# A change to a kernel

A Trainium2 kernel in Tile for eight cores. Each change is traced through the code before it is run; then its result is given, and at the end why.

## The inputs

From the reference program:

~~~python
D_MODEL = 1024
BATCH = 1
SEQ = 256
DEPTH = 2
N_MIXERS = 2
N_LAYERS_A = (DEPTH + 1) // 2
N_LAYERS_B = DEPTH // 2
A_HEADS = 16
A_HEAD_DIM = D_MODEL // A_HEADS
A_GROUPS = ((128, 1), (512, 4), (2048, 16))
A_N_GROUPS = len(A_GROUPS)
A_PAD = A_GROUPS[-1][0]
Q_BLOCK = 128
B_INNER = 2 * D_MODEL
B_HEADS = 4
B_HEAD_DIM = B_INNER // B_HEADS
B_CONV = 4
B_QKV_BLOCK = 4
B_CHUNK = 128
D_FF = 4 * D_MODEL
PLE_DIM = 256
EPS = 1e-6
NEG_INF = -1e30
kernel_name = 'hybrid_dilated_attn_mlstm_trunk'
_first_inputs = setup_float32
~~~

The reference program's inputs, by name, type and shape, before any split over the cores:

~~~text
x: bfloat16 [1, 256, 1024]
p: bfloat16 [2, 1, 256, 256]
a_norm: bfloat16 [1, 1024]
a_w_qkv: bfloat16 [1, 1024, 9216]
a_q_gain: bfloat16 [1, 3, 64]
a_k_gain: bfloat16 [1, 3, 64]
a_w_o: bfloat16 [1, 1024, 1024]
b_norm: bfloat16 [1, 1024]
b_w_up: bfloat16 [1, 1024, 4096]
b_conv_w: bfloat16 [1, 4, 2048]
b_conv_b: bfloat16 [1, 2048]
b_w_q: bfloat16 [1, 512, 4, 4]
b_w_k: bfloat16 [1, 512, 4, 4]
b_w_v: bfloat16 [1, 512, 4, 4]
b_w_gate: bfloat16 [1, 6144, 8]
b_b_gate: bfloat16 [1, 8]
b_h_gain: bfloat16 [1, 2048]
b_skip: bfloat16 [1, 2048]
b_w_down: bfloat16 [1, 2048, 1024]
mlp_norm: bfloat16 [2, 1024]
mlp_w1: bfloat16 [2, 1024, 4096]
mlp_w2: bfloat16 [2, 4096, 1024]
ple_norm: bfloat16 [2, 1024]
ple_w_gate: bfloat16 [2, 1024, 1024]
ple_w_proj: bfloat16 [2, 256, 1024]
~~~

## The kernel

This version passes the check below.

~~~python
import numpy as np
import ml_dtypes
import concourse.bass as bass
from concourse import mybir
from concourse.libnrt import PhysicalAddress
from concourse.replica_groups import get_dma_mask_from_physical, logical_to_physical_core_id
from concourse.dve_ops import TENSOR_TENSOR_REDUCE, TENSOR_TENSOR_REDUCE_ADD_MIN
ALL = ("core_a", "core_b", "hbm")
PAIR = ("core_a", "core_b")
G = [list(range(8))]
EPS = 1e-6
DUMP = None
def input_shard_spec():
    return {
        "mlp_w1": (None, None, ALL),
        "mlp_w2": (None, ALL, None),
        "b_conv_w": (None, None, PAIR),
        "b_conv_b": (None, PAIR),
        "b_h_gain": (None, ALL),
        "b_skip": (None, ALL),
        "b_w_q": (None, PAIR, None, None),
        "b_w_k": (None, PAIR, None, None),
        "b_w_v": (None, PAIR, None, None),
    }
def _consts():
    p = np.arange(128)
    def tt(b):
        return 4 * (p // 2) + 2 * b + p % 2
    BIG = 1e30
    def block(bq, bk, window, dil):
        d = tt(bq)[:, None] - tt(bk)[None, :]
        ok = (d >= 0) & (d <= window) & (d % dil == 0)
        return np.where(ok, d, BIG)
    dist = np.concatenate(
        [
            block(0, 1, 128, 1),
            block(0, 0, 128, 1),
            block(0, 0, 512, 4),
            block(0, 0, 2048, 16),
            block(1, 0, 128, 1),
        ],
        axis=1,
    )
    causal = np.where(p[None, :] >= p[:, None], 0.0, BIG)
    causal = np.concatenate([causal, np.zeros((128, 128))], axis=1)
    blk = (p[:, None] // 4 == np.arange(32)[None, :]).astype(np.float32)
    cb = np.concatenate([dist, causal, blk], axis=1).astype(ml_dtypes.bfloat16)
    cc = np.zeros((8, 128, 4), np.float32)
    for c in range(8):
        for j in range(2):
            h = 2 * c + j
            cc[c, :, j] = -8.0 * 2.0 ** (-8.0 * (h + 1) / 16)
        g = np.arange(64) % 8
        cc[c, :64, 2] = g == c // 2
        cc[c, :64, 3] = g == 4 + c // 2
    return cb, cc
def kernel(tc, ins, outs):
    E = mybir.EngineType
    with tc.tile_pool(name="sb", bufs=1) as wp, tc.tile_pool(
        name="ps", bufs=7, space=bass.MemoryType.PSUM
    ) as pp, tc.tile_pool(name="pw", bufs=1, space=bass.MemoryType.PSUM) as wpp, tc.manual_schedule(engines={E.PE, E.Activation, E.DVE, E.Pool, E.SP}):
        _body(tc, ins, outs, wp, pp, wpp)
TAGS = dict(
    qkT="t4a", h16="t4c", dw="t4c", xr="t4d", BD="t4d",
    sc00="t2a", sc01="t2b", sc10="t2c", sc11="t2d", pc2="t2a", pc3="t2b", pz="t2c", sgz="t2d",
    bias="t5", xmp="t5", qk="t6", xc="t6", vb="t2g", xo="t2g",
    Wd1="WQ", WQ="WQ", Wo="Wo", Wd0="Wo", wg0="wg", wg1="wg", w1_0="w1", w1_1="w1", w2_0="w2", w2_1="w2",
    wpj0="wpj", wpj1="wpj", pr0="pr", pr1="pr", hT0_m0="hT0", hT0_b="hT0", hT0_m1="hT0", hT1_m0="hT1", hT1_b="hT1", hT1_m1="hT1", fin0="t4b", fin1="t4a", a0="a", a1="a",
    x5="xg_m0", pps1="pps0", x5p="x2p", VA="VR", VR="VR",
    junk="jk", junk2="jk2", jk="jk", PT="jk2",
    P00="t1a", l1="t1a", P01="t1b", lf="t1b", P10="t1c", F="t1c", P11="t1d", bs="t1d",
    pts00="t1e", Nm="t1e", pts01="t1f", mt="t1f", v="t15", ar="t15",
)
def _body(tc, ins, outs, wp, pp, wpp):
    nc = tc.nc
    bf, f16, f32, f32r = mybir.dt.bfloat16, mybir.dt.float16, mybir.dt.float32, mybir.dt.float32r
    A = mybir.ActivationFunctionType
    O = mybir.AluOpType
    act, dve, pe, pool, sp = nc.scalar, nc.vector, nc.tensor, nc.gpsimd, nc.sync
    out = outs[0]
    SYNC = mybir.DependencyInfo(mybir.DependencyClass.Sync, mybir.DependencyReason.DATA)
    def dump(name, ap):
        if DUMP is not None:
            DUMP(tc, name, ap)
    cb_np, cc_np = _consts()
    cb_d = nc.inline_tensor(cb_np, name="c_b")
    cc_d = nc.inline_tensor(cc_np, name="c_c")
    def sb(name, shape, dt):
        return wp.tile(shape, dt, name=name, tag=TAGS.get(name, name))
    def bank(shape, dt=f32):
        return pp.tile(shape, dt, name="bank", tag="b")
    def load(dst, src, after=None):
        i = sp.dma_start(out=dst, in_=src)
        if after is not None:
            tc.add_manual_dep(i.ins, after.ins.name, SYNC, reason="bulk gate")
        return i
    act.preload_act_table_set("natural_log_exp_and_others")
    xr = sb("xr", [128, 2, 1024], bf)
    xv = ins["x"][0].rearrange("(u b e) d -> b u e d", b=2, e=2)
    VA = sb("VA", [1, 1024], bf)
    load(xr[:, 0, :], xv[0])
    load(VA[:], ins["a_norm"][:, :])
    load(xr[:, 1, :], xv[1])
    pid = sp.snap(sp.partition_id())
    wqkv = ins["a_w_qkv"][0].rearrange("(k p) (g w n) -> g w p k n", p=128, g=3, w=3)
    WQt = sb("WQ", [128, 9, 8, 128], bf)
    WQ = {}
    order = [(0, 0), (0, 1), (1, 0), (1, 1), (2, 0), (2, 1), (0, 2), (1, 2), (2, 2)]
    def load_wqkv(gw):
        g, w = gw
        t = WQt[:, g * 3 + w, :, :]
        load(t, wqkv[g, w][:, :, bass.ds(pid * 128, 128)])
        WQ[gw] = t
    load_wqkv(order[0])
    QG = sb("QG", [6, 64], bf)
    load(QG[0:3, :], ins["a_q_gain"][0])
    load(QG[3:6, :], ins["a_k_gain"][0])
    for gw in order[1:6]:
        load_wqkv(gw)
    cb = sb("cb", [128, 928], bf)
    load(cb[:], cb_d[:, :])
    cc = sb("cc", [128, 4], f32)
    load(cc[:], cc_d[bass.ds(pid, 1), :, :].rearrange("a p n -> (a p) n"))
    for gw in order[6:]:
        load_wqkv(gw)
    xo = sb("xo", [32, 1024], bf)
    load(xo[:], ins["x"][0][bass.ds(pid * 32, 32), :])
    VR = sb("VR", [5, 1024], bf)
    load(VR[0:2, :], ins["mlp_norm"][:, :])
    load(VR[2:4, :], ins["ple_norm"][:, :])
    load(VR[4:5, :], ins["b_norm"][:, :])
    Wo = sb("Wo", [128, 8, 1024], bf)
    wov = ins["a_w_o"][0].rearrange("(k p) n -> p k n", p=128)
    for j in range(4):
        load(Wo[:, 2 * j : 2 * j + 2, :], wov[:, 2 * j : 2 * j + 2, :])
    pr0 = sb("pr0", [32, 256], bf)
    load(pr0[:], ins["p"][0, 0][bass.ds(pid * 32, 32), :])
    dist = cb[:, 0:640]
    causal = cb[:, 640:896]
    blkm = cb[:, 896:928]
    onesb = sb("onesb", [128, 256], bf)
    pool.memset(onesb[:], 1.0)
    identb_ = sb("identb", [128, 128], bf)
    pool.affine_select(
        out=identb_[:], in_=onesb[:, 0:128], pattern=[[-1, 128]], compare_op=O.is_equal, fill=0.0, base=0, channel_multiplier=1
    )
    identb = identb_[:]
    onesf = sb("onesf", [128, 256], f32)
    pool.memset(onesf[:], 1.0)
    blk1f = sb("blk1f", [128, 128], f32)
    pool.memset(blk1f[:], 0.0)
    pool.memset(blk1f[0:64, 0:64], 1.0)
    pool.memset(blk1f[64:128, 64:128], 1.0)
    epst = sb("epst", [128, 1], f32)
    pool.memset(epst[:], EPS)
    eps64 = sb("eps64", [128, 1], f32)
    pool.memset(eps64[:], EPS / 4096)
    lneps = sb("lneps", [128, 1], f32)
    pool.memset(lneps[:], float(np.log(512 * EPS)))
    ident16 = sb("ident16", [128, 128], f16)
    pool.tensor_copy(ident16[:], identb)
    ident64 = sb("ident64", [128, 128], f16)
    pool.tensor_scalar_mul(ident64[:], identb, 64.0)
    blk1 = sb("blk1", [128, 128], f32r)
    dve.tensor_copy(blk1[:], blk1f[:])
    bias = sb("bias", [128, 2, 640], f32)
    wbank = wpp.tile([128, 256], f32, name="wbank")
    def warm(n):
        for _ in range(n):
            pe.matmul(wbank[:, 0:256], identb, onesb[:], start=True, stop=True)
    ppid = pool.snap(pool.partition_id())
    spar = pool.snap(ppid % 2)
    poth = pool.snap(256 - spar * 256)
    pown = pool.snap(spar * 256)
    CV = sb("CV", [4, 256], bf)
    HS = sb("HS", [2, 256], bf)
    junk = sb("junk", [128, 1024], bf)
    junk2 = sb("junk2", [128, 1024], bf)
    ms = sb("ms", [128, 2], f32)
    r64 = sb("r64", [128, 2], f32)
    dgx = sb("dgx", [128, 2, 128], f16)
    warm(9)
    gvp = bank([128, 8, 2], bf)
    for k in range(8):
        pe.transpose(gvp[:, k, 0:1], VA[:, k * 128 : k * 128 + 128], identb[0:1, 0:1])
    ga = sb("ga", [128, 8], f32)
    dve.tensor_scalar(ga[:], gvp[:, :, 0], 1.0 / 64, None, O.mult)
    act.activation(junk[:], xr[:, 0, :], A.Square, accum_out=ms[:, 0:1])
    dve.custom_op(
        TENSOR_TENSOR_REDUCE, out=junk2[:], in0=xr[:, 1, :], in1=xr[:, 1, :], s0=0.0, s1=1.0, accum_out=ms[:, 1:2]
    )
    xT = [bank([128, 2, 256]) for _ in range(4)]
    for b in range(2):
        act.activation(r64[:, b : b + 1], ms[:, b : b + 1], A.Ln, scale=1.0 / (1024 * 4096), bias=eps64[:])
        act.activation(r64[:, b : b + 1], r64[:, b : b + 1], A.Exp, scale=-0.5)
        act.activation(dgx[:, b, :], identb, A.Copy, scale=r64[:, b : b + 1])
        warm(2 - b)
        for k in range(8):
            pe.matmul(
                xT[k // 2][:, k % 2, b * 128 : b * 128 + 128],
                xr[:, b, k * 128 : k * 128 + 128],
                dgx[:, b, :],
                start=True,
                stop=True,
                skip_group_check=True,
            )
    h16 = sb("h16", [128, 8, 256], f16)
    KO = (0, 2, 1, 3, 4, 6, 5, 7)
    for k in KO:
        if k // 2 % 2 == 0:
            act.activation(h16[:, k, :], xT[k // 2][:, k % 2, :], A.Copy, scale=ga[:, k : k + 1])
        else:
            dve.tensor_scalar_mul(h16[:, k, :], xT[k // 2][:, k % 2, :], ga[:, k : k + 1])
    qk = sb("qk", [128, 2, 3, 256], f32r)
    qg = sb("qg", [128, 6], f32)
    PS, sqs, sqi = {}, {}, []
    def proj(i, mid):
        g, w = order[i]
        PS[i] = bank([128, 2, 256])
        for n, k in enumerate(KO):
            if n == 6:
                mid()
            pe.matmul(PS[i][:, 0, :], WQ[g, w][:, k, :], h16[:, k, :], start=(n == 0), stop=(n == 7), skip_group_check=True)
    def sq_of(i):
        sqs[i] = sb("sq%d" % (i % 2), [128, 256], f32r)
        sqi.append(act.activation(sqs[i][:], PS[i][:, 0, :], A.Square, scale=0.125))
    def ss_of(i):
        pe.matmul(PS[i][:, 1, :], blk1[:], sqs[i][:], start=True, stop=True, skip_group_check=True)
    def qk_of(i):
        g, w = order[i]
        rs = sb("rs%d" % (i % 2), [128, 256], f32)
        act.activation(rs[:], PS[i][:, 1, :], A.Ln, bias=epst[:])
        act.activation(rs[:], rs[:], A.Exp, scale=-0.5)
        dve.scalar_tensor_tensor(
            qk[:, w, g, :], PS[i][:, 0, :], qg[:, w * 3 + g : w * 3 + g + 1], rs[:], O.mult, O.mult
        )
    def gains():
        qgp = bank([128, 8], bf)
        for j in range(2):
            pe.transpose(qgp[j * 64 : j * 64 + 64, 0:6], QG[:], identb[0:6, 0:6])
        dve.tensor_copy(qg[:], qgp[:, 0:6])
    for i in range(6):
        proj(i, (lambda: ss_of(i - 1)) if i else (lambda: None))
        sq_of(i)
        if i:
            qk_of(i - 1)
        if i == 4:
            for j in range(2):
                dve.tensor_scalar_mul(bias[:, j, :], dist, cc[:, j : j + 1])
        if i == 0:
            gains()
        if i == 3:
            g_l = sqi[-1]
    og = sb("og", [128, 8, 32], f16)
    og_cm = tc.collective(replica_groups=G, shared_outs=[og[:]], sems=1)
    og_cc = og_cm.__enter__()
    first = []
    def sld(out, in_):
        i = pool.dma_start(out=out, in_=in_)
        if not first:
            tc.add_manual_dep(i.ins, g_l.ins.name, SYNC, reason="small loads gate")
            first.append(i)
    CB = sb("CB", [1, 256], bf)
    BW = sb("BW", [128, 3, 4, 4], bf)
    WG = sb("WG", [128, 3, 2, 8], bf)
    BG = sb("BG", [8, 1], bf)
    for j, n in enumerate(("b_w_q", "b_w_k", "b_w_v")):
        wv = ins[n][0].rearrange("b j k -> (b j) k")
        sld(out=BW[:, j, 0:2, :], in_=wv[bass.ds(pown, 256), :].rearrange("(c p) k -> p c k", p=128))
        sld(out=BW[:, j, 2:4, :], in_=wv[bass.ds(poth, 256), :].rearrange("(c p) k -> p c k", p=128))
    for j in range(3):
        sld(
            out=WG[:, j, :, :],
            in_=ins["b_w_gate"][0][bass.ds(ppid * 256 + 2048 * j, 256), :].rearrange("(c p) g -> p c g", p=128),
        )
    sld(out=BG[:], in_=ins["b_b_gate"].rearrange("a g -> g a"))
    sld(out=CB[:, 0:256], in_=ins["b_conv_b"][:, bass.ds(pown, 256)])
    sld(out=CV[:], in_=ins["b_conv_w"][0][:, bass.ds(pown, 256)])
    sld(out=HS[0:1, :], in_=ins["b_h_gain"][:, :])
    sld(out=HS[1:2, :], in_=ins["b_skip"][:, :])
    def bd(j, c):
        return BD[:, j, c, :, :].rearrange("p n k -> p (n k)")
    blocks = {0: [(0, 1), (0, 0), (1, 0), (2, 0)], 1: [(0, 1), (1, 1), (2, 1), (0, 0)]}
    units = [(0, 0), (1, 0), (0, 1), (1, 1)]
    S = {u: bank([128, 512]) for u in units}
    vp = bank([128, 2, 128])
    def scores(gs, us):
        for h, b in us:
            for j, (g, kb) in enumerate(blocks[b]):
                if g in gs:
                    i_ = pe.matmul(
                        S[h, b][:, j * 128 : j * 128 + 128],
                        qk[h * 64 : h * 64 + 64, 0, g, b * 128 : b * 128 + 128],
                        qk[h * 64 : h * 64 + 64, 1, g, kb * 128 : kb * 128 + 128],
                        start=True,
                        stop=True,
                    )
        return i_
    v = sb("v", [128, 2, 3, 128], f16)
    def vproj(g):
        for b in range(2):
            for k in range(8):
                d_ = vp[:, b, :] if g == 0 else vp2[:, b, g - 1, :]
                pe.matmul(d_, h16[:, k, b * 128 : b * 128 + 128], WQ[g, 2][:, k, :], start=(k == 0), stop=(k == 7))
    g_s = scores((0,), units[0:2])
    ss_of(5)
    qk_of(5)
    scores((0,), units[2:4])
    scores((1,), units)
    vproj(0)
    act.copy(v[:, :, 0, :], vp[:])
    scores((2,), units)
    vp2 = bank([128, 2, 2, 128])
    vproj(1)
    vproj(2)
    P, dgr = {}, {}
    mn = {u: sb("mn%d%d" % u, [128, 1], f32) for u in units}
    dn = {u: sb("dn%d%d" % u, [128, 1], f32) for u in units}
    rd = {u: sb("rd%d%d" % u, [128, 1], f32) for u in units}
    sc = {u: sb("sc%d%d" % u, [128, 512], f32) for u in units}
    def smax(u):
        h, b = u
        dve.custom_op(
            TENSOR_TENSOR_REDUCE_ADD_MIN,
            out=sc[u][:],
            in0=S[u][:],
            in1=bias[:, h, b * 128 : b * 128 + 512],
            s0=3.0e38,
            s1=-0.125,
            accum_out=mn[u][:],
        )
        P[u] = sb("P%d%d" % u, [128, 512], f16)
        act.activation(P[u][:], sc[u][:], A.Exp, scale=-1.0, bias=mn[u][:], accum_out=dn[u][:])
    def rdg(u, eng):
        dve.reciprocal(rd[u][:], dn[u][:])
        dgr[u] = sb("dg%d%d" % u, [128, 128], f16)
        eng.tensor_scalar_mul(dgr[u][:], ident16[:], rd[u][:])
    PTS = {}
    def ptr(u, eng):
        pt = bank([128, 512])
        for j in range(4):
            pe.matmul(pt[:, j * 128 : j * 128 + 128], P[u][:, j * 128 : j * 128 + 128], dgr[u][:], start=True, stop=True)
        PTS[u] = sb("pts%d%d" % u, [128, 512], f16)
        if eng is act:
            act.copy(PTS[u][:], pt[:])
        else:
            dve.tensor_copy(PTS[u][:], pt[:])
    oT = [bank([128, 128]) for b in range(2)]
    osb = sb("osb", [128, 256], f16)
    def pv(u):
        h, b = u
        for j, (g, kb) in enumerate(blocks[b]):
            pe.matmul(
                oT[b][h * 64 : h * 64 + 64, :],
                v[:, kb, g, h * 64 : h * 64 + 64],
                PTS[u][:, j * 128 : j * 128 + 128],
                start=(j == 0),
                stop=(j == 3),
            )
    def o_out(b):
        return dve.tensor_copy(
            osb[:].rearrange("p (u b e) -> p b u e", b=2, e=2)[:, b], oT[b][:].rearrange("p (u e) -> p u e", e=2)
        )
    smax(units[0])
    smax(units[1])
    smax(units[2])
    rdg(units[0], dve)
    smax(units[3])
    rdg(units[1], dve)
    ptr(units[0], dve)
    xsm = bank([128, 480], bf)
    xop = xsm[:, 0:256].rearrange("p (k t) -> p k t", k=8)
    for k in range(8):
        pe.transpose(xop[:, k, :], xo[:, k * 128 : k * 128 + 128], identb[0:32, 0:32])
    gvp = xsm[:, 256:304].rearrange("p (k t) -> p k t", k=8)
    for k in range(8):
        pe.transpose(gvp[:, k, 0:5], VR[:, k * 128 : k * 128 + 128], identb[0:5, 0:5])
    rdg(units[2], dve)
    act.copy(v[:, :, 1:3, :], vp2[:])
    rdg(units[3], dve)
    ptr(units[1], act)
    ptr(units[2], dve)
    pv(units[0])
    ptr(units[3], act)
    pv(units[1])
    o_out(0)
    pv(units[2])
    pv(units[3])
    g_q = o_out(1)
    x0 = sb("x0", [128, 256], bf)
    act.copy(x0[:], xop.rearrange("p k t -> p (k t)"))
    gv = sb("gv", [128, 8, 5], f32)
    act.copy(gv[:], gvp[:, :, 0:5])
    dump("osb", osb[:])
    n = og_cc.remote_dma_broadcast_einops(og[:], osb[:], remote_sem=og_cc.sems[0], rearrange="R p (S t) -> S p R t")
    og_cc.wait_inc(og_cc.sems[0], n, acquire=[og[:]])
    og_cm.__exit__(None, None, None)
    BD = sb("BD", [128, 3, 4, 32, 4], bf)
    for j in range(3):
        for c in range(4):
            dve.tensor_tensor(
                BD[:, j, c, :, :],
                BW[:, j, c, :].unsqueeze(1).broadcast_to([128, 32, 4]),
                blkm.unsqueeze(2).broadcast_to([128, 32, 4]),
                O.mult,
            )
    def bc_k(ap, n=4):
        return ap.unsqueeze(1).broadcast_to([128, n, 32])
    def v3(ap, k=4):
        return ap.rearrange("p (k t) -> p k t", k=k)
    def H(h):
        return slice(h * 128, h * 128 + 128)
    def proj32(W, rhs_of, nk, dst, h, start=True):
        W = W if isinstance(W, list) else [W]
        first = None
        for m in range(4):
            mm = 4 * h + m
            for k in range(nk):
                i = pe.matmul(
                    dst[:, m * 32 : m * 32 + 32],
                    W[k // 8][:, k % 8, mm * 128 : mm * 128 + 128],
                    rhs_of(k),
                    start=(start and k == 0),
                    stop=(k == nk - 1),
                    skip_group_check=not start,
                )
                first = first or i
        return first
    def resid(dst, parts, h):
        for n, t in enumerate(parts):
            pe.matmul(dst, identb, t[:, H(h)], start=(n == 0), stop=False, skip_group_check=True)
    def hilo(dst, src, h):
        dve.tensor_copy(dst[0][:, H(h)], src)
        return dve.tensor_tensor(dst[1][:, H(h)], src, dst[0][:, H(h)], O.subtract)
    def hl(name):
        return [sb(name + "h", [128, 256], bf), sb(name + "l", [128, 256], bf)]
    class Norm:
        def __init__(self, gi, tag, dt):
            self.gi, self.tag = gi, tag
            self.sq = sb("sq_" + tag, [128, 256], bf)
            self.xg = sb("xg_" + tag, [128, 256], dt)
        def square(self, x, h, eng=None):
            if eng is dve:
                dve.tensor_tensor(self.sq[:, H(h)], x, x, O.mult)
            else:
                act.activation(self.sq[:, H(h)], x, A.Square)
        def gained(self, x, h):
            g = gv[:, 4 * h : 4 * h + 4, self.gi].unsqueeze(2).broadcast_to([128, 4, 32])
            return dve.tensor_tensor(v3(self.xg[:, H(h)]), v3(x), g, O.mult)
        def ln(self, pad=0):
            m = bank([128, 32])
            for k in range(8):
                if k == 4:
                    warm(pad)
                pe.matmul(m[:], onesb[:, 0:128], self.sq[:, k * 32 : k * 32 + 32], start=(k == 0), stop=(k == 7))
            l = sb("ln_" + self.tag, [128, 32], f32)
            act.activation(l[:], m[:], A.Ln, scale=1.0 / 1024, bias=epst[:])
            return l
        def r(self, l, scale=-0.5):
            r = sb("r_" + self.tag, [128, 32], f32)
            act.activation(r[:], l[:], A.Exp, scale=scale)
            return r
        def h(self, r, scale):
            h = sb("h_" + self.tag, [128, 256], f16)
            for j in range(2):
                self.last = dve.scalar_tensor_tensor(
                    v3(h[:, H(j)]), v3(self.xg[:, H(j)]), scale, bc_k(r[:]), O.mult, O.mult
                )
            return h
    def gather(h, tag, dt):
        hT = [sb("hT%d_" % j + tag, [128, 8, 128], dt) for j in range(2)]
        with tc.collective(replica_groups=G, shared_outs=[hT[0][:], hT[1][:]], sems=2) as cc_:
            ns = []
            for j in range(2):
                src = h(j) if callable(h) else h[:, H(j)]
                ns.append(cc_.remote_dma_broadcast_einops(hT[j][:], src, remote_sem=cc_.sems[j], repeat="R p f -> S p R f"))
            for j in range(2):
                cc_.wait_inc(cc_.sems[j], ns[j], acquire=[hT[j][:]])
        return hT
    def tok(hT, k):
        return hT[k // 4][:, :, (k % 4) * 32 : (k % 4) * 32 + 32]
    def mlp_up(i, hT, w1, dt, mid=None):
        a = sb("a%d" % i, [128, 4, 256], dt)
        first = None
        ub = [bank([128, 256]) for f in range(4)]
        for kh in range(2):
            if kh and mid:
                mid()
            for f in range(4):
                for k in range(4 * kh, 4 * kh + 4):
                    m = pe.matmul(
                        ub[f][:].rearrange("p (r t) -> p r t", r=8),
                        w1[:, k, f * 128 : f * 128 + 128],
                        tok(hT, k),
                        start=(k == 0),
                        stop=(k == 7),
                    )
                    first = first or m
                if kh:
                    rl = sb("rl%d" % f, [128, 256], dt)
                    act.activation(rl[:], ub[f][:], A.Relu)
                    dve.tensor_tensor(a[:, f, :], rl[:], rl[:], O.mult)
        return a, first
    def mlp_down(i, a, w2, dt, mid=None):
        ys = [sb("ys%d" % q, [128, 8, 64], dt) for q in range(4)]
        yr = [sb("yr%d" % q, [128, 8, 64], dt) for q in range(4)]
        with tc.collective(replica_groups=G, shared_outs=[t[:] for t in yr], sems=4) as cc_:
            y = [bank([128, 2, 256]) for _ in range(3)]
            y3 = [bank([128, 256]) for _ in range(2)]
            def part(q, fs):
                for m in range(2):
                    for f in fs:
                        pe.matmul(
                            y[q][:, m, :] if q < 3 else y3[m][:],
                            w2[f][:, (2 * q + m) * 128 : (2 * q + m) * 128 + 128],
                            a[:, f, :],
                            start=(f == 0 and (m == 0 or q == 3)),
                            stop=(f == 3),
                            skip_group_check=True,
                        )
            part(0, (0, 1, 2))
            part(1, (0, 1, 2))
            ns = []
            for q in range(4):
                part(q, (3,) if q < 2 else range(4))
                d_ = ys[q][:].rearrange("p s (m t) -> p s m t", m=2)
                if q < 3:
                    s_ = y[q][:].rearrange("p m (s t) -> p s m t", s=8)
                    dve.tensor_copy(d_, s_) if q != 1 else act.copy(d_, s_)
                else:
                    dve.tensor_copy(d_[:, :, 0, :], y3[0][:].rearrange("p (s t) -> p s t", s=8))
                    last = act.copy(d_[:, :, 1, :], y3[1][:].rearrange("p (s t) -> p s t", s=8))
                if q == 1 and mid:
                    mid()
                ns.append(
                    cc_.remote_dma_broadcast_einops(
                        yr[q][:], ys[q][:], remote_sem=cc_.sems[q], rearrange="R p S f -> S p R f"
                    )
                )
            for q in range(4):
                cc_.wait_inc(cc_.sems[q], ns[q], acquire=[yr[q][:]])
        return yr, last
    def fold(s, yr, idm, h, start):
        first = None
        for q in range(2):
            for r in range(8):
                i = pe.matmul(
                    s[:, q * 64 : q * 64 + 64],
                    idm,
                    yr[2 * h + q][:, r, :],
                    start=(start and q + r == 0),
                    stop=(r == 7),
                    skip_group_check=True,
                )
                first = first or i
        return first
    def zproj(W, x, z, mid=None):
        for kh in range(2):
            if kh and mid:
                mid()
            for mm in range(8):
                for k in range(4 * kh, 4 * kh + 4):
                    pe.matmul(
                        z[mm // 4][:, (mm % 4) * 32 : (mm % 4) * 32 + 32],
                        W[:, k, mm * 128 : mm * 128 + 128],
                        x[:, k * 32 : k * 32 + 32],
                        start=(k == 0 and mm % 4 == 0),
                        stop=(k == 7),
                        skip_group_check=True,
                    )
    def ple_in(i, pr):
        tp = bank([128, 2, 32], bf)
        for k in range(2):
            pe.transpose(tp[:, k, :], pr[:, k * 128 : k * 128 + 128], identb[0:32, 0:32])
        pT = sb("pT%d" % i, [128, 2, 32], bf)
        dve.tensor_copy(pT[:], tp[:])
        return pT
    def ple_proj(wpj, pT):
        pj = [bank([128, 128]) for _ in range(2)]
        for h in range(2):
            proj32(wpj, lambda k: pT[:, k, :], 2, pj[h], h)
        return pj
    def load_w1(i, after):
        w1 = sb("w1_%d" % i, [128, 8, 512], bf)
        load(w1[:], ins["mlp_w1"][i].rearrange("(k p) n -> p k n", p=128), after)
        return w1
    def load_w2(i, after):
        t = sb("w2_%d" % i, [128, 4, 1024], bf)
        v_ = ins["mlp_w2"][i].rearrange("(k p) n -> p k n", p=128)
        for f in range(0, 4, 2):
            load(t[:, f : f + 2, :], v_[:, f : f + 2, :], after)
        return [t[:, f, :] for f in range(4)]
    def load_wg(i, t, js, after):
        v_ = ins["ple_w_gate"][i].rearrange("(k p) n -> p k n", p=128)
        for j in js:
            load(t[:, :, j * 256 : j * 256 + 256], v_[:, :, j * 256 : j * 256 + 256], after)
    def load_wpj(i, after):
        wpj = sb("wpj%d" % i, [128, 2, 1024], bf)
        v_ = ins["ple_w_proj"][i].rearrange("(k p) n -> p k n", p=128)
        for h in range(2):
            load(wpj[:, :, h * 512 : h * 512 + 512], v_[:, :, h * 512 : h * 512 + 512], after)
        return wpj
    w1 = sb("w1_0", [128, 8, 512], bf)
    w1v = ins["mlp_w1"][0].rearrange("(k p) n -> p k n", p=128)
    for j in range(2):
        load(w1[:, 4 * j : 4 * j + 4, :], w1v[:, 4 * j : 4 * j + 4, :], g_q)
    w2_ = sb("w2_0", [128, 4, 1024], bf)
    w2v = ins["mlp_w2"][0].rearrange("(k p) n -> p k n", p=128)
    load(w2_[:, 0, :], w2v[:, 0, :])
    w2 = [w2_[:, f, :] for f in range(4)]
    wg0 = sb("wg0", [128, 8, 1024], bf)
    yo = [bank([128, 128]) for _ in range(2)]
    x1 = hl("x1")
    nm = Norm(0, "m0", f32)
    for h in range(2):
        resid(yo[h][:], [x0], h)
    warm(2)
    for h in range(2):
        i = proj32(Wo, lambda k: og[:, k, :], 8, yo[h], h, start=False)
        if h == 0:
            g_o = i
        nm.square(yo[h][:], h)
        nm.gained(yo[h][:], h)
    warm(2)
    h1 = nm.h(nm.r(nm.ln()), 0.125)
    g_n = nm.last
    hT1 = gather(h1, "m0", f16)
    for h in range(2):
        hilo(x1, yo[h][:], h)
    xmp = sb("xmp", [128, 2, 260], f16)
    dve.memset(xmp[:], 0.0)
    bg = sb("bg", [8, 1], f32)
    dve.tensor_scalar(bg[:], BG[:], 0.125, None, O.mult)
    sel = sb("sel", [64, 128], f32)
    seli = sb("seli", [64, 128], f32r)
    dve.tensor_scalar_mul(seli[:], onesf[0:64, 0:128], cc[0:64, 2:3])
    dve.tensor_scalar_mul(sel[:], onesf[0:64, 0:128], cc[0:64, 3:4])
    csm = bank([128, 128], bf)
    cvp = csm[:, 0:24].rearrange("p (k t) -> p k t", k=4)
    for c in range(2):
        pe.transpose(cvp[:, c, 0:4], CV[:, c * 128 : c * 128 + 128], identb[0:4, 0:4])
    hsp = csm[:, 24:28].rearrange("p (k t) -> p k t", k=2)
    for c in range(2):
        pe.transpose(hsp[:, c, :], HS[:, c * 128 : c * 128 + 128], identb[0:2, 0:2])
    prp = csm[:, 64:128].rearrange("p (k t) -> p k t", k=2)
    for k in range(2):
        pe.transpose(prp[:, k, :], pr0[:, k * 128 : k * 128 + 128], identb[0:32, 0:32])
    BDT = bank([128, 8, 128], bf)
    BVT = bank([128, 2, 128], bf)
    for c in range(4):
        for j in range(2):
            pe.transpose(BDT[:, j * 4 + c, :], bd(j, c), identb)
    for c in range(2):
        pe.transpose(BVT[:, c, :], bd(2, c), identb)
    BDTs = sb("BDTs", [128, 10, 128], bf)
    act.copy(BDTs[:, 0:8, :], BDT[:])
    act.copy(BDTs[:, 8:10, :], BVT[:])
    cv = sb("cv", [128, 2, 4], f32)
    act.copy(cv[:], cvp[:, 0:2, 0:4])
    hs = sb("hs", [128, 2, 2], f32)
    act.copy(hs[:], hsp)
    pT0 = sb("pT0", [128, 2, 32], bf)
    act.copy(pT0[:], prp)
    warm(7)
    dsk = sb("dsk", [128, 2, 128], bf)
    for c in range(2):
        dve.tensor_scalar(dsk[:, c, :], identb, hs[:, c, 1:2], 0.5, O.mult, O.mult)
    dw = sb("dw", [128, 2, 4, 128], bf)
    for c in range(2):
        for j in range(4):
            dve.tensor_scalar_mul(dw[:, c, j, :], identb, cv[:, c, j : j + 1])
    Mp = bank([128, 4, 128])
    for c in range(4):
        pe.matmul(Mp[:, c, :], BDTs[:, c, :], BDTs[:, 4 + c, :], start=True, stop=True)
    Mqk = sb("Mqk", [128, 4, 128], f16)
    act.activation(Mqk[:], Mp[:], A.Copy, scale=0.25)
    gbp = bank([128, 256])
    pe.matmul(gbp[:], onesb[0:1, 0:128], HS[0:1, :], start=True, stop=True)
    GB = sb("GB", [128, 256], f32)
    act.copy(GB[:], gbp[:])
    warm(2)
    a0, g_h = mlp_up(0, hT1, w1, f16)
    load(w2_[:, 1, :], w2v[:, 1, :], g_n)
    load(w2_[:, 2:4, :], w2v[:, 2:4, :])
    load_wg(0, wg0, (0, 1, 2), None)
    w1b = sb("w1_1", [128, 8, 512], bf)
    w1v1 = ins["mlp_w1"][1].rearrange("(k p) n -> p k n", p=128)
    w1v = ins["mlp_w1"][1].rearrange("(k p) n -> p k n", p=128)
    Wd = [sb("Wd%d" % j, [128, 8, 1024], bf) for j in range(2)]
    wdv = ins["b_w_down"][0].rearrange("(k p) n -> p k n", p=128)
    def load_wd(mjs, after):
        for m, j in mjs:
            load(Wd[j][:, :, m * 256 : m * 256 + 256], wdv[:, 8 * j : 8 * j + 8, m * 256 : m * 256 + 256], after)
    yr0, g_y = mlp_down(0, a0, w2, f16)
    Wx = sb("Wx", [128, 8, 256], bf)
    Wz = sb("Wz", [128, 8, 256], bf)
    wup = ins["b_w_up"][0].rearrange("(k p) n -> p k n", p=128)
    load_wg(0, wg0, (3,), g_y)
    wpj0 = load_wpj(0, None)
    load(Wx[:], wup[:, :, bass.ds(pid * 256, 256)])
    load(Wz[:], wup[:, :, bass.ds(pid * 256 + 2048, 256)])
    load(w1b[:, 0, :], w1v[:, 0, :])
    x2p = sb("x2p", [128, 256], f32)
    nm = Norm(2, "p0", f32)
    x2b = [bank([128, 128]) for _ in range(2)]
    for h in range(2):
        resid(x2b[h][:], x1, h)
    for h in range(2):
        i = fold(x2b[h], yr0, ident64[:], h, False)
        if h == 0:
            g_f = i
        nm.square(x2b[h][:], h)
        nm.gained(x2b[h][:], h)
    warm(2)
    l = nm.ln()
    r = nm.r(l)
    act.preload_act_table_set("exp_and_others")
    h2 = nm.h(r, 1.0 / 64)
    dve.tensor_copy(x2p[:, H(0)], x2b[0][:])
    dve.tensor_copy(x2p[:, H(1)], x2b[1][:])
    x3 = sb("x3", [128, 256], f32)
    x3s = hl("x3")
    nm = Norm(4, "b", f32)
    warm(4)
    z = [bank([128, 128]) for _ in range(2)]
    th = [sb("tg%d" % h, [128, 128], f32) for h in range(2)]
    zproj(wg0, h2, z)
    pj = ple_proj(wpj0, pT0)
    for h in range(2):
        act.activation(th[h][:], z[h][:], A.Tanh, scale=32.0)
    warm(3)
    for h in range(2):
        dve.scalar_tensor_tensor(th[h][:], th[h][:], 1.0, pj[h][:], O.add, O.mult)
        dve.scalar_tensor_tensor(x3[:, H(h)], th[h][:], 0.5, x2p[:, H(h)], O.mult, O.add)
        if h == 0:
            nm.square(x3[:, H(0)], 0, dve)
    nm.gained(x3[:, H(0)], 0)
    nm.square(x3[:, H(1)], 1, dve)
    nm.gained(x3[:, H(1)], 1)
    act.preload_act_table_set("natural_log_exp_and_others")
    dump("x3", x3[:])
    h3 = nm.h(nm.r(nm.ln(3)), 1.0)
    act.preload_act_table_set("exp_and_others")
    hB = gather(h3, "b", f16)
    for h in range(2):
        g_x = hilo(x3s, x3[:, H(h)], h)
    wcp = bank([128, 2, 2, 8])
    for c in range(2):
        for j in range(2):
            pe.matmul(wcp[:, c, 0, :], BDTs[:, j * 4 + c, :], WG[:, j, c, :], start=(j == 0), stop=(j == 1))
        pe.matmul(wcp[:, c, 1, :], BDTs[:, 8 + c, :], WG[:, 2, c, :], start=True, stop=True)
    WC = sb("WC", [128, 2, 2, 8], f16)
    dve.tensor_scalar(WC[:, :, 0, :], wcp[:, :, 0, :], 0.5, None, O.mult)
    dve.tensor_copy(WC[:, :, 1, :], wcp[:, :, 1, :])
    warm(11)
    xc = sb("xc", [128, 2, 256], f16)
    th = sb("th", [128, 2, 256], f32)
    sz = sb("sz", [128, 2, 256], f32)
    xmr = sb("xmr", [128, 2, 260], f16)
    xcr = sb("xcr", [128, 2, 256], f16)
    gr = sb("gr", [64, 256], f32)
    gs = sb("gs", [8, 256], f32)
    ym = sb("qkT", [128, 4, 256], f16)
    vb = sb("vb", [128, 2, 512], bf)
    def xcv(c):
        return (xc if c < 2 else xcr)[:, c % 2, :]
    def up(W, c, dst, ks=range(8)):
        for k in ks:
            pe.matmul(
                dst.rearrange("p (r t) -> p r t", r=8),
                W[:, k, c * 128 : c * 128 + 128],
                tok(hB, k),
                start=(k == 0),
                stop=(k == 7),
            )
    def conv(c):
        p = bank([128, 256])
        for j in range(4):
            pe.matmul(p[:], dw[:, c, j, :], xmp[:, c, j : j + 256], start=(j == 0), stop=False)
        pe.matmul(p[:], CB[:, c * 128 : c * 128 + 128], onesb[0:1, :], start=False, stop=True)
        act.activation(th[:, c, :], p[:], A.Tanh, scale=0.5)
        dve.scalar_tensor_tensor(xc[:, c, :], th[:, c, :], 1.0, p[:], O.add, O.mult)
    def yproj(cs):
        p = bank([128, 2, 256])
        for c in cs:
            pe.matmul(p[:, c % 2, :], Mqk[:, c, :], xcv(c), start=True, stop=True)
        dve.tensor_copy(ym[:, cs[0] : cs[0] + 2, :], p[:])
    def values(b):
        p = bank([128, 512])
        for c in range(4):
            x_ = (xmp if c < 2 else xmr)[:, c % 2, 3 + b * 128 : 131 + b * 128]
            pe.matmul(p[:, c * 128 : c * 128 + 128], x_, bd(2, c), start=True, stop=True)
        act.copy(vb[:, b, :], p[:])
    def s_e(t, src):
        act.activation(t, src, A.Exp, scale=-1.0)
    def s_l(t):
        act.activation(t, t, A.Ln, bias=1.0)
    def to_partner(cc_, dst, src, sem, lsem):
        for arm in tc.SwitchCoreId([mybir.EngineType.Pool]):
            peer = logical_to_physical_core_id(arm.logical ^ 1, arm.node_id_4)
            pa = PhysicalAddress.from_phys(peer, node_id=arm.node_id_4)
            mask = get_dma_mask_from_physical(arm.pa.phys, peer)
            cc_.remote_dma(dst, src, remote_sem=sem, local_sem=lsem, pid=pa.pnc, routing_id=pa.rid, dma_engine_mask=mask)
        return bin(mask).count("1")
    with tc.collective(replica_groups=G, shared_outs=[xmr[:], xcr[:], gr[:]], sems=5) as cc_:
        xb = [bank([128, 256]) for _ in range(2)]
        up(Wx, 0, xb[0][:], range(0, 4))
        up(Wx, 1, xb[1][:], range(0, 4))
        for c in range(2):
            up(Wx, c, xb[c][:], range(4, 8))
        act.copy(xmp[:, 0, 3:259], xb[0][:])
        dve.tensor_copy(xmp[:, 1, 3:259], xb[1][:])
        n_m = to_partner(cc_, xmr[:], xmp[:], cc_.sems[0], cc_.sems[3])
        load_wd(((0, 0), (1, 0)), g_x)
        load(w1b[:, 1:3, :], w1v[:, 1:3, :])
        conv(0)
        conv(1)
        n_c = to_partner(cc_, xcr[:], xc[:], cc_.sems[1], cc_.sems[4])
        gp = bank([8, 256])
        for c in range(2):
            pe.matmul(gp[:], WC[:, c, 1, :], xmp[:, c, 3:259], start=(c == 0), stop=False)
        zp = [bank([128, 256])]
        up(Wz, 0, zp[0][:], range(0, 4))
        for c in range(2):
            pe.matmul(gp[:], WC[:, c, 0, :], xc[:, c, :], start=False, stop=(c == 1))
        g_g = act.activation(gs[:], gp[:], A.Identity, bias=bg[:])
        n_g = cc_.remote_dma_broadcast_einops(gr[:], gs[:], remote_sem=cc_.sems[2], repeat="R g f -> S (R g) f")
        for sem, n, t in zip(cc_.sems, (n_m, n_c, n_g), (xmr, xcr, gr)):
            cc_.wait_inc(sem, n, acquire=[t[:]])
        for sem, n, t in zip(cc_.sems[3:], (n_m, n_c), (xmp, xc)):
            cc_.wait_inc(sem, n, acquire_for_writing=[t[:]])
    load_wd(((0, 1), (1, 1), (2, 0), (2, 1)), g_g)
    w2t = sb("w2_1", [128, 4, 1024], bf)
    w2v = ins["mlp_w2"][1].rearrange("(k p) n -> p k n", p=128)
    w2b = [w2t[:, f, :] for f in range(4)]
    wg1 = sb("wg1", [128, 8, 1024], bf)
    dump("gr", gr[:])
    act.preload_act_table_set("natural_log_exp_and_others")
    up(Wz, 0, zp[0][:], range(4, 8))
    pz = sb("pz", [128, 256], f32)
    sgz = sb("sgz", [128, 2, 256], f32)
    dve.tensor_scalar(pz[:], zp[0][:], -44.0, None, O.max)
    values(0)
    values(1)
    yproj((0, 1))
    gri = sb("gri", [64, 256], f32r)
    pool.tensor_copy(gri[:], gr[:])
    gf, gi = bank([128, 256]), bank([128, 256])
    pe.matmul(gf[:], sel[:], gr[:], start=True, stop=True)
    l1 = sb("l1", [128, 256], f32)
    mf = sb("lf", [128, 256], f32)
    F = sb("F", [128, 256], f32)
    bs = sb("bs", [128, 256], f32)
    dve.tensor_scalar(l1[:], gf[:], -44.0, None, O.max)
    dve.tensor_scalar(mf[:], gf[:], 44.0, 0.0, O.add, O.min)
    s_e(l1[:], l1[:])
    s_l(l1[:])
    s_e(sgz[:, 0, :], pz[:])
    pe.matmul(gi[:], seli[:], gri[:], start=True, stop=True)
    yproj((2, 3))
    zp.append(bank([128, 256]))
    up(Wz, 1, zp[1][:])
    s_e(sgz[:, 1, :], zp[1][:])
    pool.tensor_scalar(sgz[:, 1, :], sgz[:, 1, :], 1.0e18, None, O.min)
    for c in range(2):
        s_l(sgz[:, c, :])
        s_e(sgz[:, c, :], sgz[:, c, :])
    dve.tensor_tensor_scan(F[:], mf[:], l1[:], 0.0, O.add, O.subtract)
    dve.tensor_tensor(bs[:], gi[:], F[:], O.subtract)
    Nm = sb("Nm", [128, 256], f32)
    dve.tensor_tensor_scan(Nm[:], bs[:], bs[:], -3.0e38, O.max, O.max)
    ST = bank([128, 384])
    def st(c):
        pe.matmul(
            ST[:, 0:256], xcv(c)[:, 0:128], ym[:, c, :], start=(c == 0), stop=(c == 3), skip_group_check=True
        )
        pe.matmul(
            ST[:, 256:384], xcv(c)[:, 128:256], ym[:, c, 128:256], start=False, stop=(c == 3), skip_group_check=True
        )
    for c in range(4):
        st(c)
    small = bank([128, 8])
    colp, mcp, dnp = small[:, 0:2], small[:, 2:4], small[:, 4:6]
    for b in range(2):
        pe.matmul(colp[:, b : b + 1], bs[0:1, b * 128 : b * 128 + 128], onesf[0:1, 0:1], start=True, stop=True)
    warm(3)
    cols = sb("cols", [128, 2], f32)
    act.copy(cols[:], colp)
    Nc = sb("Nc", [128, 2, 128], f32)
    ar = sb("ar", [128, 384], f32)
    for b in range(2):
        dve.tensor_tensor(Nc[:, b, :], Nm[:, b * 128 : b * 128 + 128], causal[:, 0:128], O.add)
    def dec(dst, src, b):
        return act.activation(dst, src, A.Exp, scale=-1.0, bias=cols[:, b : b + 1])
    g_d = dec(ar[:, 128:256], Nm[:, 128:256], 0)
    load_wd(((3, 0), (3, 1)), g_d)
    load(w1b[:, 3, :], w1v1[:, 3, :])
    dec(ar[:, 0:128], Nc[:, 0, :], 0)
    dec(ar[:, 256:384], Nc[:, 1, :], 1)
    mt = sb("mt", [128, 256], f32)
    pool.tensor_tensor(mt[:], F[:], Nm[:], O.add)
    pool.tensor_tensor(sz[:, 0, :], sgz[:, 0, :], pz[:], O.mult)
    for b in range(2):
        pe.matmul(mcp[:, b : b + 1], mt[0:1, b * 128 : b * 128 + 128], onesf[0:1, 0:1], start=True, stop=True)
    warm(1)
    em = sb("em", [128, 2], f32)
    PT = sb("PT", [128, 384], bf)
    dve.scalar_tensor_tensor(PT[:, 0:128], ST[:, 0:128], 512.0**-0.5, ar[:, 0:128], O.mult, O.mult)
    dve.scalar_tensor_tensor(PT[:, 128:384], ST[:, 128:384], 512.0**-0.5, ar[:, 128:384], O.mult, O.mult)
    dve.tensor_scalar(em[:], mcp, -28.0, None, O.max)
    dve.tensor_tensor(sz[:, 1, :], sgz[:, 1, :], zp[1][:], O.mult)
    act.activation(em[:], em[:], A.Exp, scale=-2.0, bias=lneps[:])
    ng = sb("ng", [128, 2, 256], bf)
    ssq = sb("ssq", [128, 2], f32)
    jk = sb("jk", [128, 512], bf)
    d2 = sb("d2", [128, 2], f32)
    srcs = {0: [(0, 0)], 1: [(128, 0), (256, 1)]}
    pn = {b: bank([128, 512]) for b in range(2)}
    def acc(dst, b, rhs):
        n_ = len(srcs[b])
        for j, (off, s) in enumerate(srcs[b]):
            pe.matmul(dst, PT[:, off : off + 128], rhs(s), start=(j == 0), stop=(j == n_ - 1))
    for b in range(2):
        acc(pn[b][:], b, lambda s: vb[:, s, :])
        acc(dnp[:, b : b + 1], b, lambda s: onesb[:, 0:1])
    obp = [bank([128, 256]) for c in range(2)]
    for c in range(2):
        pe.matmul(obp[c][:], dsk[:, c, :], xc[:, c, :], start=True, stop=False, skip_group_check=True)
    rh = sb("rh", [128, 2], f32)
    act.activation(jk[:], pn[0][:], A.Square, accum_out=ssq[:, 0:1])
    act.activation(d2[:], dnp, A.Square, scale=(512 * EPS) ** 0.5)
    act.activation(jk[:], pn[1][:], A.Square, accum_out=ssq[:, 1:2])
    dve.tensor_tensor(d2[:], d2[:], em[:], O.max)
    dve.tensor_tensor(ng[:, 0, :], pn[0][:, 0:256], GB[:], O.mult)
    dve.tensor_tensor(ssq[:], ssq[:], d2[:], O.add)
    dve.tensor_tensor(ng[:, 1, :], pn[1][:, 0:256], GB[:], O.mult)
    dgr_ = sb("dgh", [128, 2, 128], bf)
    act.activation(rh[:], ssq[:], A.Ln, scale=1.0 / 512)
    act.activation(rh[:], rh[:], A.Exp, scale=-0.5)
    dve.tensor_scalar_mul(dgr_[:, 0, :], identb, rh[:, 0:1])
    act.activation(dgr_[:, 1, :], identb, A.Copy, scale=rh[:, 1:2])
    ob = [sb("ob%d" % c, [128, 8, 32], bf) for c in range(2)]
    obr = [sb("obr%d" % c, [128, 8, 32], bf) for c in range(2)]
    for c in range(2):
        for b in range(2):
            pe.matmul(
                obp[c][:, b * 128 : b * 128 + 128], ng[:, b, c * 128 : c * 128 + 128], dgr_[:, b, :],
                start=False, stop=True, skip_group_check=True,
            )
    with tc.collective(replica_groups=G, shared_outs=[obr[0][:], obr[1][:]], sems=2) as cc_:
        ns = []
        for c in range(2):
            g_b = dve.tensor_tensor(
                ob[c][:], obp[c][:].rearrange("p (s t) -> p s t", s=8), sz[:, c, :].rearrange("p (s t) -> p s t", s=8), O.mult
            )
            ns.append(
                cc_.remote_dma_broadcast_einops(obr[c][:], ob[c][:], remote_sem=cc_.sems[c], rearrange="R p S f -> S p R f")
            )
        for c in range(2):
            cc_.wait_inc(cc_.sems[c], ns[c], acquire=[obr[c][:]])
    g_b = dve.tensor_copy(jk[:, 0:256], ob[1][:].rearrange("p s t -> p (s t)"))
    load(w1b[:, 4:8, :], w1v1[:, 4:8, :], g_b)
    load(w2t[:, 0, :], w2v[:, 0, :])
    x4 = sb("x4", [128, 256], f32)
    nm = Norm(1, "m1", bf)
    yd = [bank([128, 128]) for _ in range(2)]
    for h in range(2):
        resid(yd[h][:], x3s, h)
    warm(4)
    def x4_half(h):
        for c in range(2):
            for m in range(4):
                mm = 4 * h + m
                for r in range(8):
                    k = 2 * r + c
                    pe.matmul(
                        yd[h][:, m * 32 : m * 32 + 32],
                        Wd[k // 8][:, k % 8, mm * 128 : mm * 128 + 128],
                        obr[c][:, r, :],
                        start=False,
                        stop=(c == 1 and r == 7),
                        skip_group_check=True,
                    )
        i = nm.gained(yd[h][:], h)
        if h == 0:
            load(w2t[:, 1, :], w2v[:, 1, :], i)
        nm.square(yd[h][:], h)
        return nm.xg[:, H(h)]
    hT4 = gather(x4_half, "m1", bf)
    for h in range(2):
        i = dve.tensor_copy(x4[:, H(h)], yd[h][:])
        g_4 = i if h == 0 else g_4
    r4 = []
    a1, g_h = mlp_up(1, hT4, w1b, bf, lambda: r4.append(nm.r(nm.ln(), -1.0)))
    r4 = r4[0]
    pr1 = sb("pr1", [32, 256], bf)
    load(pr1[:], ins["p"][1, 0][bass.ds(pid * 32, 32), :], g_4)
    load(w2t[:, 2:4, :], w2v[:, 2:4, :])
    load_wg(1, wg1, (0, 1), None)
    wgv = ins["ple_w_gate"][1].rearrange("(k p) n -> p k n", p=128)
    load(wg1[:, 0:4, 512:768], wgv[:, 0:4, 512:768])
    pT1 = []
    yr1, g_y = mlp_down(1, a1, w2b, bf, lambda: pT1.append(ple_in(1, pr1)))
    load(wg1[:, 0:4, 768:1024], wgv[:, 0:4, 768:1024], g_y)
    load(wg1[:, 4:8, 512:1024], wgv[:, 4:8, 512:1024])
    wpj1 = load_wpj(1, None)
    x5 = sb("x5", [128, 256], f32)
    nm = Norm(3, "p1", bf)
    t5 = sb("t5", [128, 256], f32)
    for h in range(2):
        f_ = bank([128, 128])
        i = fold(f_, yr1, identb, h, True)
        if h == 0:
            pass
        dve.tensor_tensor(v3(t5[:, H(h)]), v3(f_[:]), bc_k(r4[:]), O.mult)
        dve.tensor_tensor(x5[:, H(h)], t5[:, H(h)], x4[:, H(h)], O.add)
        nm.square(x5[:, H(h)], h)
        nm.gained(x5[:, H(h)], h)
    dump("x5", x5[:])
    x6b = sb("x6b", [128, 2, 2, 2, 32], bf)
    z = [bank([128, 128]) for _ in range(2)]
    r5 = []
    def norm5():
        r5.append(nm.r(nm.ln()))
        act.preload_act_table_set("exp_and_others")
    zproj(wg1, nm.xg, z, norm5)
    r5 = r5[0]
    pj = ple_proj(wpj1, pT1[0])
    os_ = [sb("os%d" % h, [64, 256], bf) for h in range(2)]
    fin = [sb("fin%d" % h, [64, 8, 256], bf) for h in range(2)]
    zs = [sb("tg%d" % h, [128, 128], f32) for h in range(2)]
    for h in range(2):
        dve.tensor_tensor(v3(zs[h][:]), v3(z[h][:]), bc_k(r5[:]), O.mult)
        act.activation(zs[h][:], zs[h][:], A.Tanh, scale=0.5)
    with tc.collective(replica_groups=G, shared_outs=[fin[0][:], fin[1][:]], sems=4) as cc_:
        ns = []
        for h in range(2):
            dve.scalar_tensor_tensor(zs[h][:], zs[h][:], 1.0, pj[h][:], O.add, O.mult)
            z_ = zs[h][:].rearrange("p (q j t) -> p j q t", q=2, j=2)
            x_ = x5[:, H(h)].rearrange("p (q j t) -> p j q t", q=2, j=2)
            for j in range(2):
                dve.scalar_tensor_tensor(x6b[:, h, j], z_[:, j], 0.5, x_[:, j], O.mult, O.add)
            op = bank([64, 2, 128], bf)
            for j in range(2):
                pe.transpose(op[:, j, :], x6b[:, h, j].rearrange("p q t -> p (q t)"), identb)
            act.copy(os_[h][:], op[:].rearrange("p j d -> p (j d)"))
            for q in range(2):
                ns.append(
                    cc_.remote_dma_broadcast_einops(
                        fin[h][q * 32 : q * 32 + 32],
                        os_[h][q * 32 : q * 32 + 32],
                        remote_sem=cc_.sems[2 * h + q],
                        repeat="R p f -> S p R f",
                    )
                )
        for h in range(2):
            for q in range(2):
                cc_.wait_inc(cc_.sems[2 * h + q], ns[2 * h + q], acquire=[fin[h][q * 32 : q * 32 + 32]])
    for h in range(2):
        for q in range(2):
            c0 = h * 512 + q * 256
            o_ = out[0, :, c0 : c0 + 256].rearrange("(r t) c -> t r c", r=8)
            sp.dma_start(out=o_, in_=fin[h][q * 32 : q * 32 + 32])
~~~

## The check

Each version is built for the chip and then run in the instruction-level simulator with its race detector on. The run must end, and the outputs must be finite and agree with the reference within bounds. A version can fail by a data race, a semaphore race, a deadlock, NaN or inf, wrong values, a read of memory that it has not written, or a refusal by the build. The simulator fills memory that was never written with NaN and refuses most reads of bytes that still belong to an earlier tile. Tile gives a tile its slot at its first write; tiles of one tag take their slots in the order in which the code first writes them, while other ready work may be reordered; a deadlock over slots is found when the kernel is built.

## Change 1, to the kernel above

~~~diff
--- before.py
+++ after.py
@@ -699,7 +699,7 @@
     wpj0 = load_wpj(0, None)
     load(Wx[:], wup[:, :, bass.ds(pid * 256, 256)])
     load(Wz[:], wup[:, :, bass.ds(pid * 256 + 2048, 256)])
-    load(w1b[:, 0, :], w1v[:, 0, :])
+    load(w1b[:, 0:3, :], w1v1[:, 0:3, :])
     x2p = sb("x2p", [128, 256], f32)
     nm = Norm(2, "p0", f32)
     x2b = [bank([128, 128]) for _ in range(2)]
@@ -812,7 +812,7 @@
         dve.tensor_copy(xmp[:, 1, 3:259], xb[1][:])
         n_m = to_partner(cc_, xmr[:], xmp[:], cc_.sems[0], cc_.sems[3])
         load_wd(((0, 0), (1, 0)), g_x)
-        load(w1b[:, 1:3, :], w1v[:, 1:3, :])
+        load(w1b[:, 3:5, :], w1v1[:, 3:5, :])
         conv(0)
         conv(1)
         n_c = to_partner(cc_, xcr[:], xc[:], cc_.sems[1], cc_.sems[4])
@@ -894,7 +894,7 @@
         return act.activation(dst, src, A.Exp, scale=-1.0, bias=cols[:, b : b + 1])
     g_d = dec(ar[:, 128:256], Nm[:, 128:256], 0)
     load_wd(((3, 0), (3, 1)), g_d)
-    load(w1b[:, 3, :], w1v1[:, 3, :])
+    load(w1b[:, 5:7, :], w1v1[:, 5:7, :])
     dec(ar[:, 0:128], Nc[:, 0, :], 0)
     dec(ar[:, 256:384], Nc[:, 1, :], 1)
     mt = sb("mt", [128, 256], f32)
@@ -958,9 +958,8 @@
             )
         for c in range(2):
             cc_.wait_inc(cc_.sems[c], ns[c], acquire=[obr[c][:]])
-    g_b = dve.tensor_copy(jk[:, 0:256], ob[1][:].rearrange("p s t -> p (s t)"))
-    load(w1b[:, 4:8, :], w1v1[:, 4:8, :], g_b)
-    load(w2t[:, 0, :], w2v[:, 0, :])
+    load(w2t[:, 0:2, :], w2v[:, 0:2, :], g_b)
+    load(w2t[:, 2, :], w2v[:, 2, :])
     x4 = sb("x4", [128, 256], f32)
     nm = Norm(1, "m1", bf)
     yd = [bank([128, 128]) for _ in range(2)]
@@ -983,26 +982,25 @@
                     )
         i = nm.gained(yd[h][:], h)
         if h == 0:
-            load(w2t[:, 1, :], w2v[:, 1, :], i)
+            load(w2t[:, 3, :], w2v[:, 3, :], i)
         nm.square(yd[h][:], h)
         return nm.xg[:, H(h)]
     hT4 = gather(x4_half, "m1", bf)
     for h in range(2):
         i = dve.tensor_copy(x4[:, H(h)], yd[h][:])
         g_4 = i if h == 0 else g_4
+    load(w1b[:, 7, :], w1v1[:, 7, :], g_4)
     r4 = []
     a1, g_h = mlp_up(1, hT4, w1b, bf, lambda: r4.append(nm.r(nm.ln(), -1.0)))
     r4 = r4[0]
     pr1 = sb("pr1", [32, 256], bf)
-    load(pr1[:], ins["p"][1, 0][bass.ds(pid * 32, 32), :], g_4)
-    load(w2t[:, 2:4, :], w2v[:, 2:4, :])
-    load_wg(1, wg1, (0, 1), None)
+    load(pr1[:], ins["p"][1, 0][bass.ds(pid * 32, 32), :])
+    load_wg(1, wg1, (0, 1, 2), None)
     wgv = ins["ple_w_gate"][1].rearrange("(k p) n -> p k n", p=128)
-    load(wg1[:, 0:4, 512:768], wgv[:, 0:4, 512:768])
+    load(wg1[:, 0:2, 768:1024], wgv[:, 0:2, 768:1024])
     pT1 = []
     yr1, g_y = mlp_down(1, a1, w2b, bf, lambda: pT1.append(ple_in(1, pr1)))
-    load(wg1[:, 0:4, 768:1024], wgv[:, 0:4, 768:1024], g_y)
-    load(wg1[:, 4:8, 512:1024], wgv[:, 4:8, 512:1024])
+    load(wg1[:, 2:8, 768:1024], wgv[:, 2:8, 768:1024], g_y)
     wpj1 = load_wpj(1, None)
     x5 = sb("x5", [128, 256], f32)
     nm = Norm(3, "p1", bf)
~~~

### Trace

1. Hunks in order.
 - (a) The first w1b load grows from k-slice 0 to 0:3, and its source becomes `w1v1` (tag `w1`, SP queue).
 - (b) Inside the xmr/xcr/gr collective the load becomes 3:5 instead of 1:3.
 - (c) After `g_d` the load becomes 5:7 instead of 3.
 - (d) The DVE copy into `jk` is removed, with it the rebinding of `g_b`; the 4:8 load of w1b goes; w2t gets 0:2 gated on `g_b`, then slice 2.
 - (e) In `x4_half(0)` w2t slice 3 replaces slice 1.
 - (f) A new load of w1b slice 7 is gated on `g_4`, before `mlp_up(1)`.
 - (g) pr1 loses its gate; the w2t 2:4 load goes; wg1 is split anew.
 - No PSUM bank, explicit collective semaphore, tag or tile shape changes.

2. Is w1b fully written before it is read? `mlp_up(1, hT4, w1b, ...)` reads `w1[:, k, f*128 : f*128+128]` for k = 0..7 and f = 0..3. The writes are 0:3, 3:5, 5:7 and 7, which together are k = 0,1,2 / 3,4 / 5,6 / 7: eight slices, no overlap, none missing. All four are traced above `a1, g_h = mlp_up(1, ...)`, the last being `load(w1b[:, 7, :], w1v1[:, 7, :], g_4)`, three lines earlier. The read of k = 7 comes in the kh = 1 pass, so it gets a read-after-write wait on that DMA. First trip: f = 0, k = 0 needs hunk (a). Middle: k = 4 needs hunk (b). Last: f = 3, k = 7 needs hunk (f). Every trip has its writer earlier in the trace.

3. Are the sources right? `w1v1 = ins["mlp_w1"][1].rearrange("(k p) n -> p k n", p=128)` stands before `mlp_down(0, ...)`, ahead of hunk (a). The old `w1v` had been rebound to the identical expression. Both sides have shape [128, 3, 512], [128, 2, 512] or [128, 512] as the slice demands, since mlp_w1's last axis of 4096 is cut eight ways to 512. Destination and source slice indices agree in every load, so no rows are swapped.

4. Slot of tag `w1`, one buffer: the first write of w1_1 is still the load after Wz on SP. Its predecessor w1_0 is last read in `mlp_up(0, ...)`, whose matmuls depend on none of the later SP loads. The load waits for those reads and then takes the slot. The larger first load touches more bytes of the same slot, and w1_0's release covers all of it. No premature overwrite here.

5. w2t: `mlp_down(1, a1, w2b, ...)` reads slices f = 0..3 through `w2t[:, f, :]`. Writes are 0:2 and 2 after the output collective, then 3 in `x4_half` when h == 0. That gives 0,1 / 2 / 3, all traced before mlp_down. `w2v` was rebound to `ins["mlp_w2"][1]` where w2t was created and is not rebound again before these uses, so the closure in `x4_half` also sees layer 1. The first write of w2_1 needs w2_0's readers, `part` in mlp_down(0), which are long before on PE. The set is whole.

6. What is `g_b` now? The removed line had made it the jk copy. Left is the loop's `g_b = dve.tensor_tensor(ob[c][:], ...)`, bound in trip c = 0 and again in c = 1, so the name exists and names the DVE product for ob[1]. `load` adds a Sync dependency on it. That product needs obp and sz, neither of which needs w2t, so the edge points backwards in time. A gate made inside a collective and used outside is also what `g_g` and `load_wd(..., g_g)` do; the edge itself adds only an extra wait and no data depends on it.

7. Waits that went with the removed copy: it read ob[1] and wrote jk[:, 0:256]. Its output had no reader, and jk has no later writer after the two Square activations. ob[1] has no later writer either. The remote DMA still reads ob[1] after the product that writes it, and obr is awaited by `cc_.wait_inc(cc_.sems[c], ns[c], acquire=[obr[c][:]])`. On DVE the next instruction is `nm.gained(yd[h][:], h)`, which reads yd from PE and gv; its own dependencies cover it. Nothing was ordered only by the copy.

8. Could the new gate on slice 7 close a cycle? SP is manually scheduled, so its order is w2t 0:2, w2t 2, w2t 3 (after gained h = 0), w1b 7 (after `g_4`), pr1, and so on. `g_4` is the copy `x4[:, H(0)]` from yd[0]. It follows gained(0) and gained(1) on DVE and needs yd[0], written by PE in `x4_half(0)`. That PE work reads Wd and obr; the last Wd load is `load_wd(((3, 0), (3, 1)), g_d)`, ahead of all these on SP. PE then issues `x4_half(1)` and only afterwards mlp_up(1). The DVE stream reaches `g_4` without any mlp_up result: the relu squares come behind it. So k = 7 is loaded, and PE's kh = 1 pass proceeds. The mid callback `nm.r(nm.ln(), -1.0)` needs the squares on ScalarE, already queued before the Relus. No cycle.

9. PSUM pressure near that point: no `bank()` call moved. yd's two banks are released after the squares and x4 copies, which wait for no new DMA. Unchanged rotation, no new waiter on a bank.

10. pr1 without a gate: its slot (tag `pr`) held pr0, last read by the transposes into `prp` long before. The manual gate was only delay; the write-after-read dependency comes from the tile. `ple_in(1, pr1)` reads pr1 in mlp_down's mid, traced after the load. SP order also puts pr1 behind slice 7's wait.

11. wg1 coverage: `load_wg(1, wg1, (0, 1, 2), None)` writes columns 0:768 for all k. Then k 0:2 of 768:1024, then k 2:8 of 768:1024 gated on `g_y`. That is 8 × 1024 per partition with no hole, and all before `zproj(wg1, ...)`. In zproj the kh = 0, mm = 7, k = 3 read uses columns 896:1024 from the gated part, traced earlier. `g_y` is the ScalarE copy of y3[1], which reads a1 and w2t but not wg1. Slot `wg` is free once layer 0's zproj has read wg0.

12. Operand legality: every changed transfer is an SP copy from bf16 DRAM into a bf16 SBUF tile with 128 partitions leading and a contiguous last run; the Trainium skill's DMA page takes partitions from dim 0 only, which these keep. The largest has 128 × 6 runs, far below the 65,535 descriptors per engine. No cast, no PSUM. Multiple loads in flight have disjoint destinations, so their unordered completion matters to no byte, and each reader waits for the DMA it needs.

13. Weighing: the riskiest new access is the k = 7 matmul read of w1b, now loaded latest. It is closed by `load(w1b[:, 7, :], w1v1[:, 7, :], g_4)` standing before the mlp_up call, with `g_4` independent of that call. The second risk, the rebound `g_b`, is closed by the loop assignment. The change redistributes prefetches without a hole or a cycle; the forecast is that it passes.

Verdict before the run: it passes the check (chance of passing: 93 in 100).

### Result

The version passed the check.

## Why change 1 passed

A near version read memory that it had not written, or went out of bounds:

~~~text
concourse.bass_interp.WorkerFailure: Worker process crashed during simulation: 1 (exit code 1), 4 (exit code 1), 5 (exit code 1), 6 (exit code 1), 7 (exit code 1), 8 (exit code 1)
Worker 1 raised RuntimeError: Attempt to read data for sbuf tensor w1_1_796 (id: 117) accessed memory that's potentially conflicting with
- w1_0_560 (line 89, id: 88)
(The other workers' errors are in this exception's `raised`, and on stderr.)
~~~

From that version to this one:

~~~diff
--- before.py
+++ after.py
@@ -990,9 +990,9 @@
         i = dve.tensor_copy(x4[:, H(h)], yd[h][:])
         g_4 = i if h == 0 else g_4
+    load(w1b[:, 7, :], w1v1[:, 7, :], g_4)
     r4 = []
     a1, g_h = mlp_up(1, hT4, w1b, bf, lambda: r4.append(nm.r(nm.ln(), -1.0)))
     r4 = r4[0]
     pr1 = sb("pr1", [32, 256], bf)
-    load(w1b[:, 7, :], w1v1[:, 7, :], g_4)
     load(pr1[:], ins["p"][1, 0][bass.ds(pid * 32, 32), :])
     load_wg(1, wg1, (0, 1, 2), None)
~~~

The likeliest break was slice 7 of w1b, the piece loaded last. Its only writer is `load(w1b[:, 7, :], w1v1[:, 7, :], g_4)`, and `mlp_up(1, hT4, w1b, ...)` reads `w1[:, k, ...]` up to k = 7 in its kh = 1 pass. The code puts the load before the `mlp_up` call, so the matmul finds an earlier writer of those bytes and waits for the DMA.

The near version had the same load after the call. The matmul was then traced with no writer of slice 7 ahead of it. Tag `w1` has one buffer, so those bytes of the slot still belonged to layer 0's tile; the message says just that: a read of `w1_1_796` conflicts with `w1_0_560`. It does not name the slice, but slice 7 follows from the diff, since only that load's place differs. The deciding rule, that a read waits only for writers placed before it, is borne out by the pair of runs and the message.

The gate cannot close a cycle: `g_4` copies yd[0] on DVE, behind both `nm.gained` calls and ahead of any Relu square, and needs nothing from `mlp_up(1)`. The rest of w1b is 0:3, 3:5 and 5:7, all issued earlier.

The trace in hindsight. The forecast was right, by the real cause: step 2 decided it, with step 8 for the gate and step 13 naming the access. Three small statements are false. Step 2's "three lines earlier": the load stands two lines before the `mlp_up` call, with only `r4 = []` between. Step 12's "128 partitions leading" for every changed transfer: pr1, whose gate changed, is [32, 256]. Step 12's "The largest has 128 × 6 runs": the added `load_wg` column block j = 2 has 128 × 8 = 1024 runs, still far below 65,535. The pass settles the doubts about the gate cycle, the rebound `g_b`, and the w2t and wg1 coverage in the simulator; on a chip, not run.

To carry over. When a weight tile's prefetch is split anew, check that every slice's load stands in the code before the first instruction that reads it, and that the load's gate needs nothing from that reader.
